# A change to a kernel

A Trainium2 kernel in raw Bass. Each change is traced through the code before it is run; then its result is given, and at the end why.

## The inputs

From the reference program:

~~~python
D_MODEL = 1024
BATCH = 1
SEQ = 512
DEPTH = 2
DEC_BATCH = 8
DEC_SEQ = 1
PAST_LEN = 2048
PAGE_SIZE = 128
N_A = DEPTH // 2
N_B = DEPTH - N_A
PLE_DIM = 256
EPS = 1e-6
GLA_HEADS = 4
GLA_DK = D_MODEL // 2
GLA_DV = D_MODEL
GLA_HK = GLA_DK // GLA_HEADS
GLA_HV = GLA_DV // GLA_HEADS
GATE_RANK = 16
GATE_NORM = 16.0
CHUNK = 64
GLA_IN = 2 * GLA_DK + 2 * GLA_DV + GATE_RANK
SB_HEADS = 16
SB_HD = D_MODEL // SB_HEADS
SB_WIDTH = SB_HEADS * SB_HD
Q_BLOCK = 128
SB_BIAS_INIT = -8.0
kernel_name = 'yoco_gla_stickbreaking_step'
_drawn_inputs = setup_inputs
def setup_inputs(seed: int = 0) -> dict:
    key = jax.random.key(seed)
    ks = jax.random.split(key, 24)
    n_pages = PAST_LEN // PAGE_SIZE
    n_pool = (DEC_BATCH * n_pages * 5) // 4
    def nrm(k, shape, scale=1.0):
        return jax.random.normal(k, shape, jnp.float32) * scale
    perm = jax.random.permutation(ks[5], n_pool)[:DEC_BATCH * n_pages]
    page_table = perm.reshape(DEC_BATCH, n_pages).astype(jnp.int32)
    return {
        'x_prompt': nrm(ks[0], (BATCH, SEQ, D_MODEL)),
        'x_sample': nrm(ks[1], (DEC_BATCH, DEC_SEQ, D_MODEL)),
        'state_gla': nrm(ks[2], (N_A, DEC_BATCH, GLA_HEADS, GLA_HK, GLA_HV), 0.3),
        'cache_k': nrm(ks[3], (n_pool, PAGE_SIZE, SB_HEADS, SB_HD)),
        'cache_v': nrm(ks[4], (n_pool, PAGE_SIZE, SB_HEADS, SB_HD)),
        'page_table': page_table,
        'p_prompt': nrm(ks[6], (DEPTH, BATCH, SEQ, PLE_DIM)),
        'p_sample': nrm(ks[7], (DEPTH, DEC_BATCH, DEC_SEQ, PLE_DIM)),
        'g_pre': 1.0 + nrm(ks[8], (DEPTH, D_MODEL), 0.05),
        'w_ple_gate': nrm(ks[9], (DEPTH, D_MODEL, D_MODEL), D_MODEL ** -0.5),
        'w_ple_up': nrm(ks[10], (DEPTH, PLE_DIM, D_MODEL), 0.5 * PLE_DIM ** -0.5),
        'g_ple': 1.0 + nrm(ks[11], (DEPTH, D_MODEL), 0.05),
        'gla_w_in': nrm(ks[12], (N_A, D_MODEL, GLA_IN), D_MODEL ** -0.5),
        'gla_w_gk2': nrm(ks[13], (N_A, GATE_RANK, GLA_DK), GATE_RANK ** -0.5),
        'gla_b_gk': nrm(ks[14], (N_A, GLA_DK), 0.1),
        'gla_g_out': 1.0 + nrm(ks[15], (N_A, GLA_HV), 0.05),
        'gla_w_out': nrm(ks[16], (N_A, GLA_DV, D_MODEL), 0.5 * GLA_DV ** -0.5),
        'g_kv': 1.0 + nrm(ks[17], (D_MODEL,), 0.05),
        'w_kv': nrm(ks[18], (D_MODEL, 2 * SB_WIDTH), D_MODEL ** -0.5),
        'sb_w_in': nrm(ks[19], (N_B, D_MODEL, 2 * SB_WIDTH), D_MODEL ** -0.5),
        'sb_bias': SB_BIAS_INIT + nrm(ks[22], (N_B, SB_HEADS), 0.3),
        'sb_w_out': nrm(ks[20], (N_B, SB_WIDTH, D_MODEL), 0.5 * SB_WIDTH ** -0.5),
        'g_final': 1.0 + nrm(ks[21], (D_MODEL,), 0.05),
    }
def setup_inputs(seed=0):
    import zlib
    import numpy as np
    out = dict(_drawn_inputs(seed))
    spreads = {}
    factors = {'cache_k': 8.0,
     'cache_v': 7.744,
     'g_ple': 8.0,
     'gla_g_out': 4.168,
     'sb_w_in': 8.0,
     'sb_bias': 8.0,
     'sb_w_out': 7.562}
    for name, (base, spread) in spreads.items():
        noise = np.random.default_rng([zlib.crc32(name.encode()), seed]).standard_normal(out[name].shape)
        drawn = base * np.exp(spread * noise) if base else spread * noise
        out[name] = __import__('jax').numpy.asarray(drawn.astype(out[name].dtype))
    for name, factor in factors.items():
        out[name] = (out[name] * factor).astype(out[name].dtype)
    return out
~~~

## The kernel

This version passes the check below. Parts that the changes do not touch are left out, as marked.

~~~python
import concourse.bass as bass
from concourse import mybir
from contextlib import ExitStack
F32 = mybir.dt.float32
F32R = mybir.dt.float32r
BF16 = mybir.dt.bfloat16
I32 = mybir.dt.int32
ALU = mybir.AluOpType
ACT = mybir.ActivationFunctionType
AX = mybir.AxisListType
P = 128
D = 1024
KT = D // P
NP_TOK = 512
NS = 8
T = NP_TOK + NS
H2 = T // 2
TB = NP_TOK // P
PLE = 256
EPS = 1e-6
GH, HK, HV = 4, 128, 256
# ... lines 22 to 32 left out
PHASES = {}
_j = _m = 0
for _name, _n, _per in (("gk", 2, 1), ("q", 4, 1), ("k", 4, 1), ("v", 8, 1), ("g", 8, 1), ("up0", 2, 4),
                        ("wo0", 8, 1), ("ple0", 8, 1), ("q1", 8, 1), ("g1", 8, 1), ("K", 8, 1), ("V", 8, 1),
                        ("up1", 2, 4), ("wo1", 8, 1), ("ple1", 8, 1)):
    PHASES[_name] = (_j, _n, _m)
# ... lines 39 to 41 left out
WITH_SAMPLES = ("g1", "K", "V", "up1", "wo1", "ple1")
# ... lines 43 to 45 left out
S_STAGES = (("qk", 8), ("v", 8), ("g", 8), ("wo", 8), ("up", 2), ("ple", 8), ("q1", 8))
S_BLOCKS = [(name, k) for name, n in S_STAGES for k in range(n)]
S_FIRST = {name: sum(n for _, n in S_STAGES[:i]) for i, (name, _) in enumerate(S_STAGES)}
S_DONE = {name: S_FIRST[name] + n for name, n in S_STAGES}
S_BANK = {"qk": 2, "v": 6, "g": 2, "wo": 5, "up": 6, "ple": 7, "q1": 5}
S_WIDE = S_FIRST["q1"]
NSB = len(S_BLOCKS)
PAGES_AT = {}
for _name, _c in (("v", (0, 0, 0, 1, 1, 1, 1, 1)), ("g", (1,) * 8), ("up0", (2, 2)), ("wo0", (2,) * 8), ("ple0", (2,) * 8),
                  ("q1", (3,) * 8), ("g1", (2,) * 8), ("K", (3,) * 8), ("V", (2,) * 8)):
# ... lines 56 to 59 left out
for _j in range(PHASES["up1"][0]):
    _n = min(NPAGES, _n + PAGES_AT.get(_j, 0))
    PAGES_THROUGH[_j] = _n
PAGES_THROUGH[PHASES["up1"][0] - 1] = NPAGES
# ... lines 64 to 67 left out
for _e, _s in enumerate(SLOT_OF):
# ... lines 69 to 100 left out
def query_job(b):
    if b < 2:
        return PHASES["v"][0] + 2
    return min(PHASES["up1"][0] - 1, 2 + next(j for j, n in PAGES_THROUGH.items() if n >= (b - 1) * NPG))
# ... lines 105 to 111 left out
        self.engine, self.sem, self.n = engine, sem, 0
# ... lines 113 to 120 left out
def build(nc, x_prompt, x_sample, state_gla, cache_k, cache_v, page_table, p_prompt, p_sample,
# ... lines 122 to 124 left out
    with ExitStack() as ctx:
# ... lines 126 to 138 left out
        hT = new("hT", [P, KT, T])
# ... lines 140 to 145 left out
        work = new("work", [P, 4, T])
        sqacc = new("sqacc", [P, T])
        rstd = new("rstd", [P, T])
        ident = new("ident", [P, P])
        ones = new("ones", [P, P])
# ... lines 151 to 171 left out
        xa_hi, xa_lo = new("xa_hi", [P, KT, T], F32R), new("xa_lo", [P, KT, T], F32R)
# ... lines 173 to 188 left out
        kmask = work[:, 2:4, :].rearrange("p a b -> p (a b)")[:, 0:NS * P].rearrange("p (b n) -> p b n", b=NS)
# ... lines 190 to 208 left out
        gE, gD = ([at(f"{n}{i}", [P, NP_TOK], F32, off_states + (2 * i + e) * size([P, NP_TOK])) for i in range(2)]
                  for e, n in enumerate(("gE", "gD")))
        end_gla = top[0]
        xin = at("xin", [P, TB, D], F32, off_phase)
# ... lines 213 to 215 left out
        up0T = [at(f"up0T{i}", [P, 4, NP_TOK], F32, o) for i, o in enumerate((off_phase + 2 * size([P, KT, T]), off_small))]
        oP = offA + size([P, KT, T])
        pin0 = at("pin0", [P, TB, PLE], F32, oP)
        pT_hi, pT_lo = (at(n, [P, 2, NP_TOK], F32R, oP + size([P, TB, PLE]) + i * size([P, 2, NP_TOK]))
                        for i, n in enumerate(("pT_hi", "pT_lo")))
        xb_hi, xb_lo = (at(n, [P, KT, T], F32R, offB + i * size([P, KT, T])) for i, n in enumerate(("xb_hi", "xb_lo")))
        top[0] = offA
        q1T = new("q1T", [P, KT, NP_TOK])
        K1T = new("K1T", [P, KT, T])
        assert top[0] <= off_phase
        top[0] = offB + 2 * size([P, KT, T])
        g1T = new("g1T", [P, KT, T])
# ... lines 228 to 233 left out
        up1T = at("up1T", [P, KT, T], F32, off_V1)
        pT1_hi, pT1_lo = (at(n, [P, 2, T], F32R, oP + i * size([P, 2, T])) for i, n in enumerate(("pT1_hi", "pT1_lo")))
# ... lines 236 to 247 left out
        pp = [ctx.enter_context(nc.psum_tensor(f"pp{i}", [P, 2, 512], F32)) for i in range(4)]
        bank = [pp[i // 2][:, i % 2, :] for i in range(8)]
# ... lines 250 to 254 left out
        def S(name):
            if name not in sems:
                sems[name] = ctx.enter_context(nc.semaphore(name))
            return sems[name]
        block = ctx.enter_context(nc.Block())
        def weight_pair_source(p):
            name = phase_of(2 * p)
            o = (2 * p - PHASES[name][0]) * P
            w, c0 = {"q": (gla_w_in[0], 0), "k": (gla_w_in[0], 512), "v": (gla_w_in[0], 1024),
                     "g": (gla_w_in[0], 2048), "wo0": (gla_w_out[0], 0), "ple0": (w_ple_gate[0], 0),
                     "q1": (sb_w_in[0], 0), "g1": (sb_w_in[0], D), "K": (w_kv, 0), "V": (w_kv, D),
# ... lines 266 to 276 left out
        def tokens_of(x_set):
            return T if x_set >= 3 else NP_TOK
# ... lines 279 to 295 left out
        def query_banks(b):
            return pp[3] if wide(query_job(b)) else pp[1]
        NARROW_QUERIES = sum(not wide(query_job(b)) for b in range(NS))
        @block.sync
        def _(sp):
# ... lines 301 to 317 left out
            def load_block(i):
                name, k = S_BLOCKS[i]
                w, c0 = {"qk": (gla_w_in[0], 0), "v": (gla_w_in[0], 1024), "g": (gla_w_in[0], 2048), "wo": (gla_w_out[0], 0),
                         "up": (w_ple_up[0], 0), "ple": (w_ple_gate[0], 0), "q1": (sb_w_in[0], 0)}[name]
# ... lines 322 to 365 left out
            sp.wait_ge(S("kv_ss"), 16 * 4)
# ... lines 367 to 370 left out
        def _(pool):
            own = Steps(pool, S("pool_steps"))
            own.then(nc.gpsimd.memset(ident[:], 0.0))
            nc.gpsimd.affine_select(out=ident[:], in_=ident[:], compare_op=ALU.not_equal, fill=1.0, base=0,
                                    pattern=[[-1, P]], channel_multiplier=1).then_inc(S("ident"), 1)
# ... lines 376 to 378 left out
            nc.gpsimd.memset(ones[:], 1.0)
            nc.gpsimd.memset(epsc[:], EPS)
            nc.gpsimd.memset(w_raw[:, 0, :], 0.0)
            own.wait()
            folds = fold[:].rearrange("p (g t) -> p g t", t=SW)
            for g in range(GH):
                own.did(nc.gpsimd.affine_select(out=m8[:], in_=m8[:], compare_op=ALU.not_equal, fill=1.0, base=-SW * g,
                                                pattern=[[-1, NS]], channel_multiplier=1))
                own.then(nc.gpsimd.affine_select(out=folds, in_=folds, compare_op=ALU.not_equal, fill=1.0, base=-SW * g,
                                                 pattern=[[0, GH], [-1, SW]], channel_multiplier=1))
            nc.gpsimd.affine_select(out=mb[:], in_=mb[:], compare_op=ALU.not_equal, fill=1.0, base=0,
                                    pattern=[[1, NS], [-1, SW]], channel_multiplier=0).then_inc(S("consts"), 1)
            pool.wait_ge(S("wgk_in"), 16)
            nc.gpsimd.tensor_copy(raw_pair(0)[:, :, 0:RANK], wgk[:]).then_inc(S("gk_raw"), 1)
            own.did(nc.gpsimd.memset(chmask[:], 1.0))
            own.did(nc.gpsimd.memset(attmask[:], 1.0))
            own.did(nc.gpsimd.memset(maskneg[:], NEG))
            own.wait()
            nc.gpsimd.tensor_copy(identb[:], ident[:])
            nc.gpsimd.affine_select(out=maskneg[:], in_=maskneg[:], compare_op=ALU.is_ge, fill=0.0, base=0,
                                    pattern=[[1, P]], channel_multiplier=-1)
            nc.gpsimd.memset(chmask[:, 0:NP_TOK:CH], 0.0)
# ... lines 401 to 420 stand in the diff
                        s = SLOT_OF[NSB + n]
                        pool.wait_ge(S("qb_in"), n // NPG + 1)
# ... lines 423 to 439 stand in the diff
            part = bmask.rearrange("p (h d) -> p h d", d=HD)
            own.then(nc.gpsimd.affine_select(out=part, in_=part, compare_op=ALU.not_equal, fill=1.0, base=0,
                                             pattern=[[1, SH], [0, HD]], channel_multiplier=-1))
            own.then(nc.gpsimd.affine_select(out=part, in_=part, compare_op=ALU.not_equal, fill=1.0, base=32,
                                             pattern=[[1, SH], [0, HD]], channel_multiplier=-1))
            own.then(nc.gpsimd.affine_select(out=part, in_=part, compare_op=ALU.not_equal, fill=1.0, base=64,
                                             pattern=[[1, SH], [0, HD]], channel_multiplier=-1))
            nc.gpsimd.affine_select(out=part, in_=part, compare_op=ALU.not_equal, fill=1.0, base=96,
# ... lines 448 to 455 stand in the diff
            def load_pair(p):
                if p >= NJOBS // 2:
                    return
                if p >= 2:
                    act.wait_ge(S("w_split"), 2 * (p - 1))
                src = (w_ple_up[int(phase_of(2 * p)[2])].rearrange("(k p) n -> p k n", p=P)
                       if phase_of(2 * p)[:2] == "up" else weight_pair_source(p))
                act.dma_start(raw_pair(p), src).then_inc(S(f"w_in{p % 2}"), 16)
            def split_hi(j):
                if j >= NJOBS:
                    return
                p = j // 2
                if p == 0:
                    act.wait_ge(S("gk_raw"), 1)
                else:
                    act.wait_ge(S(f"w_in{p % 2}"), 16 * ((p + 1) // 2))
                if j >= 2:
                    act.wait_ge(S("mm"), tiles_through(j - 2))
                if j == 3:
                    act.wait_ge(S("w_split"), 2)
                raw, hi, _ = split_views(j)
                nc.scalar.copy(hi, raw).then_inc(S("w_hi"), 1)
                if j % 2 == 0 and j:
                    load_pair(p + 1)
            def x_hi(n, src):
                g = x_gain(n)
                if g is None:
                    nc.scalar.copy(x_parts(n)[0], src).then_inc(S("x_hi"), 1)
                else:
# ... lines 485 to 494 stand in the diff
                    nc.scalar.activation(halves(rstd[:]), pp[3][:, :, 0:H2], ACT.Sqrt,
                                         bias=epsc[:], scale=1.0 / D).then_inc(S("r_sqrt"), 1)
            def sigmoid_tile(n, src, dst):
                nc.scalar.activation(dst, src, ACT.Sigmoid).then_inc(S("sigm"), 1)
            def s_square(i, src):
                nc.scalar.activation(sgS[:], src, ACT.Square, accum_out=ssq[:, i:i + 1]).then_inc(S("s_sq"), 1)
            def s_root(i, src, n):
                nc.scalar.activation(srt[:, i:i + 1], src, ACT.Sqrt, bias=epsc[:], scale=1.0 / n).then_inc(S("s_sqrt"), 1)
            act.dma_start(xin[:, :, :], x_prompt[0].rearrange("(b p) d -> p b d", p=P)).then_inc(S("x_in"), 16)
            act.dma_start(wgk[:, :, :], gla_w_in[0].rearrange("(k p) n -> p k n", p=P)[:, :, 3072:3072 + RANK]).then_inc(S("wgk_in"), 16)
            load_pair(1)
            act.wait_ge(S("consts"), 1)
            act.wait_ge(S("gcol_t"), 1)
            nc.scalar.copy(gcol[:], bank[7][:, 0:NVEC]).then_inc(S("gcol"), 1)
            act.wait_ge(S("xs_in"), 16 * 5)
            s_square(0, xs[:])
            act.wait_ge(S("bias_mm"), 1)
            s_root(0, sC[:, 320:321], D)
            nc.scalar.copy(biasbc[:], sC[:, 416:416 + SH])
            nc.scalar.activation(nbiasbc[:], sC[:, 416:416 + SH], ACT.Copy, scale=-1.0)
            nc.scalar.copy(biascol[:], sC[:, 432:433])
            nc.scalar.activation(nbiascol[:], sC[:, 432:433], ACT.Copy, scale=-1.0).then_inc(S("bias_out"), 1)
            for k in range(KT):
                act.wait_ge(S("x_T"), k + 1)
                x_hi(k, hT[:, k, 0:NP_TOK])
                square(k, hT[:, k, 0:NP_TOK])
# ... lines 521 to 600 left out
            def o_copies(h):
# ... lines 602 to 607 left out
                nc.scalar.activation(work[:, 0, 0:NP_TOK], bank[6], ACT.Square)
                nc.scalar.activation(work[:, 1, 0:NP_TOK], bank[7], ACT.Square).then_inc(S("o_out"), 1)
# ... lines 610 to 613 left out
            for u in range(8):
# ... lines 615 to 621 left out
                sigmoid_tile(u, gT[:, u, :], work[:, 2 + u % 2, 0:NP_TOK])
# ... lines 623 to 647 left out
            for u in range(8):
                j = PHASES["wo0"][0] + u
                split_hi(j + 1)
                act.wait_ge(S("evac"), tiles_through(j))
                x_hi(2 * KT + u, hT[:, u, 0:NP_TOK])
                square(KT + u, hT[:, u, 0:NP_TOK])
                queries_at(j)
            for u in range(8):
                j = PHASES["ple0"][0] + u
# ... lines 657 to 660 left out
                sigmoid_tile(8 + u, work[:, 2 + u % 2, 0:NP_TOK], work[:, 2 + u % 2, 0:NP_TOK])
                act.wait_ge(S("h_new"), u + 1)
                x_hi(3 * KT + u, hT[:, u, :])
                square(2 * KT + u, hT[:, u, :])
                queries_at(j)
            for u in range(8):
                j = PHASES["q1"][0] + u
# ... lines 668 to 671 left out
            def kv_tile(t):
# ... lines 673 to 678 left out
                if t % 4 == 0 and t:
                    act.wait_ge(S("kv_ss"), 16 * (t // 4))
                nc.scalar.copy(sqacc[0:NS, (t % 4) * P:(t % 4 + 1) * P], bank[5][0:NS, 0:P]).then_inc(S("kv_out"), 1)
# ... lines 682 to 685 left out
                if t % 4 == 3:
                    out = (k_sample if t < 8 else v_sample)[:, 0].rearrange("b h d -> b (h d)")
                    c0 = (u - 3) * P
                    act.dma_start(out[:, c0:c0 + 512], sqacc[0:NS, 0:512]).then_inc(S("kv_ss"), 16)
                if t == 15:
                    act.dma_start(v_prompt[0].rearrange("(b p) h d -> p b (h d)", p=P), V1[:, :, :]).then_inc(S("v_st"), 16)
            for i in range(24):
# ... lines 693 to 695 left out
                if i < 8:
# ... lines 697 to 699 left out
                    sigmoid_tile(16 + i, g1T[:, i, :], work[:, 2 + i % 2, :])
                if i == 7:
                    act.wait_ge(S("mm"), last_tile("g1"))
                    for k in range(KT):
                        x_hi(4 * KT + k, hT[:, k, :])
# ... lines 705 to 758 left out
            for c in range(2):
                act.wait_ge(S("pt"), 3 + c)
                nc.scalar.copy(pT1_hi[:, c, 0:NP_TOK], bank[4 + c])
                nc.scalar.copy(pT1_hi[:, c, NP_TOK:T], bank[(3, 6)[c]][:, 0:NS]).then_inc(S("pt_hi"), 1)
            act.wait_ge(S("v_used"), NPAGES // QUAD)
            split_hi(PHASES["up1"][0])
            split_hi(PHASES["up1"][0] + 1)
# ... lines 766 to 769 left out
            for u in range(8):
# ... lines 771 to 773 left out
                x_hi(6 * KT + u, hT[:, u, :])
                square(3 * KT + u, hT[:, u, :])
            for u in range(8):
# ... lines 777 to 781 left out
                sigmoid_tile(24 + u, work[:, 2 + u % 2, :], work[:, 2 + u % 2, :])
                act.wait_ge(S("h_new"), 8 + u + 1)
                square(4 * KT + u, hT[:, u, :])
# ... lines 785 to 790 left out
        def _(dve):
# ... lines 792 to 807 left out
            def product_of(j):
                m = tiles_through(j) - 1
                dve.wait_ge(S("mm"), m + 1)
                if wide(j):
                    return pp[m % 2][:, :, 0:H2], halves
# ... lines 813 to 816 left out
            def recip(i):
                dve.wait_ge(S("r_sqrt"), i + 1)
                t = NP_TOK if i < 2 else T
                own.then(nc.vector.reciprocal(rstd[:, 0:t], rstd[:, 0:t]))
            def s_recip(i):
                dve.wait_ge(S("s_sqrt"), i + 1)
                nc.vector.reciprocal(srstd[:, i:i + 1], srt[:, i:i + 1]).then_inc(S("s_rstd"), 1)
                dve.wait_ge(S("s_rstd"), i + 1)
            def s_stationary(dst, g0):
                gain = (gcol[:, g0:g0 + 2].unsqueeze(2).unsqueeze(3).to_broadcast([P, SV, GH, SW]) if g0 == GOUT else
                        gcol[:, g0:g0 + KT].rearrange("p (g v) -> p v g", v=SV).unsqueeze(3).to_broadcast([P, SV, GH, SW]))
                nc.vector.tensor_tensor(dst[:].rearrange("p v (g t) -> p v g t", g=GH), by_feature(sB[:, 0:HV]), gain,
                                        ALU.mult).then_inc(S("s_hs"), 1)
            nc.vector.memset(xs[:], 0.0).then_inc(S("s_zero"), 1)
            nc.vector.memset(psS[:], 0.0).then_inc(S("s_zero"), 1)
            dve.wait_ge(S("bias_in"), 16)
            nc.vector.tensor_copy(biasrow[0:1, SH:P].rearrange("o (b h) -> o b h", h=SH),
                                  biasrow[0:1, 0:SH].unsqueeze(1).to_broadcast([1, NS - 1, SH])).then_inc(S("bias_row"), 1)
            dve.wait_ge(S("gcol"), 1)
            dve.wait_ge(S("s_t"), 1)
            s_stationary(hsA, 0)
            nc.vector.tensor_copy(pTs[:], sB[:, HV:HV + 2 * SW].rearrange("p (c t) -> p c t", c=2)).then_inc(S("s_p"), 1)
            s_recip(0)
            for k in range(KT):
                dve.wait_ge(S("xt"), k + 1)
                nc.vector.tensor_copy(hT[:, k, 0:NP_TOK], bank[4 + k % 4]).then_inc(S("x_T"), 1)
                if k:
                    x_lo(k - 1, hT[:, k - 1, 0:NP_TOK])
            x_lo(KT - 1, hT[:, KT - 1, 0:NP_TOK])
            split_lo(0)
            split_lo(1)
            dve.wait_ge(S("s_lr"), 1)
            nc.vector.tensor_scalar(lrS[:], sB[0:SW, 336:336 + RANK], srstd[0:SW, 0:1], None, ALU.mult).then_inc(S("s_qk"), 1)
            dve.wait_ge(S("s_used"), S_DONE["qk"])
            rows = sA["qk"]
            nc.vector.tensor_scalar(qkS[:, 0:HK], rows[:, 0:HK], srstd[:, 0:1], HK ** -0.5, ALU.mult,
                                    ALU.mult).then_inc(S("s_qk"), 1)
            nc.vector.tensor_scalar(qkS[:, HK:2 * HK], rows[:, HK:2 * HK], srstd[:, 0:1], None, ALU.mult).then_inc(S("s_qk"), 1)
            dve.wait_ge(S("s_qk"), 3)
            nc.vector.tensor_tensor(kmask, qkS[:, HK:2 * HK].unsqueeze(1).to_broadcast([P, NS, HK]),
                                    m8[:].unsqueeze(2).to_broadcast([P, NS, HK]), ALU.mult).then_inc(S("s_kmask"), 1)
            recip(0)
            src, _ = product_of(0)
            nc.vector.tensor_tensor(sqacc[0:RANK, 0:NP_TOK], src[0:RANK], rstd[0:RANK, 0:NP_TOK], ALU.mult).then_inc(S("evac"), 1)
            split_lo(2)
            dve.wait_ge(S("s_t"), 2)
            nc.vector.tensor_copy(lrT[:], sB[0:RANK, 352:352 + SW]).then_inc(S("s_lrt"), 1)
            nc.vector.tensor_tensor(qmask[:], sB[:, 0:P].rearrange("p (h t) -> p h t", h=GH).unsqueeze(2).to_broadcast([P, GH, NS, SW]),
                                    mb[:].unsqueeze(1).to_broadcast([P, GH, NS, SW]), ALU.mult).then_inc(S("s_qmask"), 1)
            dve.wait_ge(S("s_gk"), 1)
            nc.vector.tensor_tensor(dzS[:], sC[:, 384:384 + GH * NS].rearrange("p (h b) -> p h b", h=GH),
                                    gcol[:, BGK:BGK + GH].unsqueeze(2).to_broadcast([P, GH, NS]), ALU.add).then_inc(S("s_dz"), 1)
# ... lines 869 to 876 left out
            def sample_states(b):
                dve.wait_ge(S("s_outer"), (b // 2 + 1) * 2 * GH)
                for h in range(GH):
                    n = b * GH + h
                    nc.vector.scalar_tensor_tensor(s0[:, n, :], s0[:, n, :], deS[:, h, b:b + 1],
                                                   bank[4 + h][:, b % 2 * HV:(b % 2 + 1) * HV], ALU.mult, ALU.add).then_inc(S("s_new"), 1)
            q_out(0)
            for h in range(GH):
                dve.wait_ge(S("gk_mm"), h + 1)
                nc.vector.tensor_scalar(gkT[:, h, :], bank[4 + h], gcol[:, BGK + h:BGK + h + 1], None, ALU.add).then_inc(S("gk_out"), 1)
# ... lines 887 to 905 left out
            nc.vector.tensor_tensor(xs[:], xs[:], sA["wo"], ALU.add).then_inc(S("s_h"), 1)
# ... lines 907 to 915 left out
            nc.vector.tensor_tensor(xs[:], xs[:], sgS[:], ALU.add).then_inc(S("s_h"), 1)
            split_lo(11)
            normed(PHASES["v"][0], work[:, 2, :])
            dve.wait_ge(S("s_t"), 5)
            s_stationary(hsB, 8)
            nc.vector.tensor_copy(hT[:, :, NP_TOK:T].rearrange("p (g v) t -> p v g t", v=SV),
                                  by_feature(sB[:, 0:HV])[:, :, :, 0:NS]).then_inc(S("s_h"), 1)
            s_recip(3)
            def score_pages(job):
                for n in pages_at(job):
# ... lines 926 to 932 left out
                    nc.vector.tensor_reduce(zall[:, n % NPG, b * SH:(b + 1) * SH], at.rearrange("p (h d) -> p h d", d=HD),
                                            AX.X, ALU.add).then_inc(S("k_used"), 1)
            def decays_sum(h):
# ... lines 936 to 940 left out
                own.then(nc.vector.tensor_tensor_scan(g, chmask[:], g, 0.0, ALU.mult, ALU.add))
# ... lines 942 to 950 left out
            for u in range(1, 8):
# ... lines 952 to 955 left out
                normed(j, work[:, 2 + u % 2, :])
                if u == 1:
                    dve.wait_ge(S("s_used"), S_DONE["q1"])
                    nc.vector.tensor_scalar(q1L[:], sA["q1"], srstd[:, 3:4], None, ALU.mult).then_inc(S("s_q1"), 1)
# ... lines 960 to 964 left out
            def state_steps(h):
# ... lines 966 to 968 left out
                for c in range(NCH):
# ... lines 970 to 974 left out
                    else:
                        dve.wait_ge(S("st_step"), h * NCH + c)
                        ins = nc.vector.scalar_tensor_tensor(states[:, c, :], states[:, c - 1, :],
                                                             dec[:, h, c:c + 1], kv, ALU.mult, ALU.add)
                    ins.then_inc(S("st_step"), 1)
            def gate_o(h):
# ... lines 981 to 985 left out
                for vt, o in enumerate((qT, kT)):
# ... lines 987 to 991 left out
            for u in range(8):
# ... lines 993 to 997 left out
                nc.vector.tensor_tensor(gT[:, u, :], gT[:, u, :], work[:, 2 + u % 2, 0:NP_TOK], ALU.mult).then_inc(S("silu"), 1)
# ... lines 999 to 1011 left out
            def up_tiles(j, dst):
                for c in range(4):
                    m = tiles_through(j) - 4 + c
                    dve.wait_ge(S("mm"), m + 1)
                    if wide(j):
                        ins = nc.vector.tensor_copy(halves(dst[c]), pp[m % 2][:, :, 0:H2])
# ... lines 1018 to 1033 left out
            def add_residual(j, u):
                src, like = product_of(j)
                nc.vector.tensor_tensor(like(hT[:, u, :]), src, like(hT[:, u, :]), ALU.add).then_inc(S("evac"), 1)
            def add_gated(j, u, up, n):
                t = T if wide(j) else NP_TOK
                g = work[:, 2 + u % 2, 0:t]
                normed(j, work[:, 2 + u % 2, :])
                dve.wait_ge(S("sigm"), n + 1)
                own.then(nc.vector.tensor_tensor(g, g, up, ALU.mult))
                nc.vector.tensor_tensor(hT[:, u, 0:t], hT[:, u, 0:t], g, ALU.add).then_inc(S("h_new"), 1)
            for u in range(8):
                j = PHASES["wo0"][0] + u
                split_lo(j + 1)
                add_residual(j, u)
                x_lo(2 * KT + u, hT[:, u, 0:NP_TOK])
                score_pages(j)
            for u in range(8):
                j = PHASES["ple0"][0] + u
# ... lines 1052 to 1055 left out
                x_lo(3 * KT + u, hT[:, u, :])
                score_pages(j)
            for u in range(8):
                j = PHASES["q1"][0] + u
# ... lines 1060 to 1064 left out
            for i in range(24):
# ... lines 1066 to 1069 left out
                if i < 8:
                    normed(j, g1T[:, u, :])
                    dve.wait_ge(S("sigm"), 16 + u + 1)
                    nc.vector.tensor_tensor(g1T[:, u, :], g1T[:, u, :], work[:, 2 + u % 2, :], ALU.mult).then_inc(S("silu"), 1)
                    if i == 7:
                        for k in range(KT):
                            x_lo(4 * KT + k, hT[:, k, :])
                elif i < 16:
                    normed(j, K1T[:, u, :])
                else:
                    if u >= 2:
                        dve.wait_ge(S("kv_t"), 8 + u - 1)
                    normed(j, work[:, 2 + u % 2, :])
# ... lines 1083 to 1087 left out
            def head_products(h):
                dve.wait_ge(S("sig_p"), h + 1)
                A, C = psig[h % 2], pcum[h % 2]
                for q in range(TB):
                    n, s = (q + 1) * P, SEG[q]
                    rev = C[:, s + n - 1:s - 1:-1] if s else C[:, n - 1::-1]
                    own.did(nc.vector.tensor_tensor_scan(rev, rev, ones[:, 0:1].to_broadcast([P, n]), 1.0,
# ... lines 1095 to 1104 left out
            def sample_rows(b):
# ... lines 1106 to 1108 left out
                nc.vector.tensor_tensor(ob.rearrange("p (t n) -> p t n", t=2), pp[3][:, :, :],
# ... lines 1110 to 1121 left out
            own.then(nc.vector.tensor_tensor_scan(scum[:, PAST - 1::-1], scum[:, PAST - 1::-1],
                                                  ones[:, 0:1].to_broadcast([P, PAST]), 1.0, ALU.mult, ALU.mult))
# ... lines 1124 to 1142 left out
            for c in range(2):
                dve.wait_ge(S("pt_hi"), 3 + c)
                embed_lo(pT1_hi[:, c, 0:NP_TOK], pT1_lo[:, c, 0:NP_TOK], bank[4 + c], False)
                embed_lo(pT1_hi[:, c, NP_TOK:T], pT1_lo[:, c, NP_TOK:T], bank[(3, 6)[c]][:, 0:NS], True)
            j = PHASES["up1"][0]
# ... lines 1148 to 1155 left out
            for u in range(8):
# ... lines 1157 to 1159 left out
                x_lo(6 * KT + u, hT[:, u, :])
# ... lines 1161 to 1167 left out
            for k in range(KT):
                if k >= 2:
                    dve.wait_ge(S("yt_t"), k - 1)
                nc.vector.scalar_tensor_tensor(work[:, 2 + k % 2, :], hT[:, k, :], gcol[:, GFINAL + k:GFINAL + k + 1],
                                               rstd[:], ALU.mult, ALU.mult).then_inc(S("y_t"), 1)
        @block.tensor
        def _(pe):
            pe.wait_ge(S("consts"), 1)
            pe.wait_ge(S("vec_in"), 96)
            nc.tensor.transpose(bank[7][:, 0:NVEC], vrows[:, :], ident[0:NVEC, 0:NVEC]).then_inc(S("gcol_t"), 1)
            def s_transposed(src):
                for v in range(SV):
                    last = nc.tensor.transpose(sB[:, v * P:(v + 1) * P], src[:, v * P:(v + 1) * P], ident[:])
# ... lines 1181 to 1185 left out
            def s_rows(name, hs):
                n = dict(S_STAGES)[name]
# ... lines 1188 to 1201 left out
            def product(j, x0, wait_x=False):
# ... lines 1203 to 1207 left out
                for k in range(KT):
# ... lines 1209 to 1211 left out
                    for w, x, first in ((wh, xh, True), (wh, xl, False), (wl, xh, False)):
                        if wide(j):
                            for t in range(2):
                                last = nc.tensor.matmul(pp[m % 2][:, t, 0:H2], w[:, k, :], x[:, t * H2:(t + 1) * H2],
                                                        start=(k == 0 and first), stop=(k == KT - 1 and w is wl))
                        else:
                            last = nc.tensor.matmul(bank[m % 2], w[:, k, :], x[:, 0:NP_TOK],
                                                    start=(k == 0 and first), stop=(k == KT - 1 and w is wl))
                last.then_inc(S("mm"), 1)
            def up_product(j, p_hi, p_lo, n):
                pe.wait_ge(S("w_split"), j + 1)
                pe.wait_ge(S("p_ready"), n)
                _, wh, wl = split_views(j)
                for c in range(4):
                    m = tiles_through(j) - 4 + c
                    pe.wait_ge(S("evac"), m - 1)
                    for k in range(2):
                        for w, x, first in ((wh, p_hi, True), (wh, p_lo, False), (wl, p_hi, False)):
                            if wide(j):
                                for t in range(2):
                                    last = nc.tensor.matmul(pp[m % 2][:, t, 0:H2], w[:, k, c * P:(c + 1) * P],
                                                            x[:, k, t * H2:(t + 1) * H2],
                                                            start=(k == 0 and first), stop=(k == 1 and w is wl))
                            else:
# ... lines 1236 to 1250 stand in the diff
                if samples:
                    last = nc.tensor.transpose(bank[5][0:NS, 0:P], src[:, NP_TOK:T], ident[:])
                last.then_inc(done, 1)
            def query_everywhere(b):
                if b:
                    pe.wait_ge(S("qb_in"), b)
                else:
                    pe.wait_ge(S("s_q1"), 1)
                    pe.wait_ge(S("s_sqrt"), 4)
                if query_banks(b) is pp[3]:
                    pe.wait_ge(S("r_sqrt"), 3)
                for g in range(GH):
                    last = nc.tensor.matmul(query_banks(b)[:, g // 2, (g % 2) * HV:(g % 2 + 1) * HV],
                                            ident[:, SW * g + b:SW * g + b + 1].to_broadcast([P, P]), q1L[:],
                                            start=True, stop=True)
                last.then_inc(S("qb_mm"), 1)
            def queries_at(j):
                for b in range(NS):
                    if query_job(b) == j:
                        query_everywhere(b)
            pe.wait_ge(S("xs_in"), 16 * 5)
            for c in range(2):
                nc.tensor.transpose(sB[:, HV + c * SW:HV + (c + 1) * SW], psS[:, c * P:(c + 1) * P], ident[0:SW, 0:SW])
            s_transposed(xs)
            s_sum(1)
            pe.wait_ge(S("bias_row"), 1)
            nc.tensor.matmul(sC[:, 416:416 + SH], ones[0:1, :], biasrow[0:1, 0:SH], start=True, stop=True)
            nc.tensor.matmul(sC[:, 432:433], biasrow[0:1, :], ones[0:1, 0:1], start=True, stop=True).then_inc(S("bias_mm"), 1)
            pe.wait_ge(S("x_in"), 16)
            pe.wait_ge(S("gcol"), 1)
            for k in range(KT):
                if k >= 4:
                    pe.wait_ge(S("x_T"), k - 3)
                for b in range(TB):
                    last = nc.tensor.transpose(bank[4 + k % 4][:, b * P:(b + 1) * P], xin[:, b, k * P:(k + 1) * P], ident[:])
                last.then_inc(S("xt"), 1)
            pe.wait_ge(S("s_hs"), 1)
            pe.wait_ge(S("s_p"), 1)
            pe.wait_ge(S("wgk_in"), 16)
            for k in range(KT):
                last = nc.tensor.matmul(sB[0:SW, 336:336 + RANK], hsA[:, k % SV, SW * (k // SV):SW * (k // SV + 1)], wgk[:, k, :],
                                        start=(k == 0), stop=(k == KT - 1))
# ... lines 1293 to 1300 stand in the diff
            pe.wait_ge(S("s_lrt"), 1)
            pe.wait_ge(S("w2_in"), 16)
            for h in range(GH):
                last = nc.tensor.matmul(sC[:, 384 + h * NS:384 + (h + 1) * NS], w2[:, h * P:(h + 1) * P], lrT[:, 0:NS],
                                        start=True, stop=True)
            last.then_inc(S("s_gk"), 1)
            pe.wait_ge(S("x_T"), KT)
            s_rows("v", hsA)
            product(PHASES["q"][0], 0)
            pe.wait_ge(S("evac"), 1)
            pe.wait_ge(S("s_v"), 1)
            for h in range(GH):
                nc.tensor.matmul(bank[4 + h], w2[:, h * P:(h + 1) * P], sqacc[0:RANK, 0:NP_TOK],
                                 start=True, stop=True).then_inc(S("gk_mm"), 1)
            def s_outer(b):
                if b == 0:
                    pe.wait_ge(S("s_kmask"), 1)
                    pe.wait_ge(S("s_v"), 1)
                    pe.wait_ge(S("gk_out"), GH)
                if b >= 2:
                    pe.wait_ge(S("s_new"), b // 2 * 2 * GH)
# ... lines 1322 to 1362 left out
            def v_tile(u):
# ... lines 1364 to 1366 left out
                token_major(work[:, 2 + u % 2, :], S("v_t"), samples=False)
            for u in range(1, 8):
                product(PHASES["v"][0] + u, 0)
                v_tile(u - 1)
                if u == 1:
                    pe.wait_ge(S("s_hs"), 4)
                    s_rows("q1", hsB)
                queries_at(PHASES["v"][0] + u)
            def gla_scores(h):
# ... lines 1376 to 1380 left out
                for b in range(TB):
                    last = nc.tensor.transpose(bank[4][:, b * P:(b + 1) * P], kT[:, h, b * P:(b + 1) * P], ident[:])
# ... lines 1383 to 1413 left out
            def gla_square_sum(h):
                pe.wait_ge(S("o_out"), h + 1)
                pe.wait_ge(S("kd_out"), min(h + 2, GH))
                for vt in range(2):
                    last = nc.tensor.matmul(bank[4], ones[:], work[:, vt, 0:NP_TOK], start=(vt == 0), stop=(vt == 1))
# ... lines 1419 to 1424 left out
                if u % 2 == 0:
                    if h:
                        gla_output(h - 1)
                    gla_scores(h)
                else:
                    if h:
                        gla_square_sum(h - 1)
                    gla_states(h)
                queries_at(PHASES["g"][0] + u)
            def embedded(pin, c, bk):
                for b in range(TB):
                    last = nc.tensor.transpose(bank[bk][:, b * P:(b + 1) * P], pin[:, b, c * P:(c + 1) * P], ident[:])
                return last
            gla_output(GH - 1)
            pe.wait_ge(S("p_in"), 16)
            embedded(pin0, 0, 5).then_inc(S("pt"), 1)
            gla_square_sum(GH - 1)
            pe.wait_ge(S("p_ready"), 1)
            embedded(pin0, 1, 5).then_inc(S("pt"), 1)
            for u in range(2):
                up_product(PHASES["up0"][0] + u, pT_hi, pT_lo, 2)
# ... lines 1446 to 1461 stand in the diff
                if t:
                    pe.wait_ge(S("kv_out"), t)
                token_major(K1T[:, t, :] if t < 8 else work[:, 2 + t % 2, :], S("kv_t"))
            pe.wait_ge(S("qb_in"), NARROW_QUERIES)
            for i in range(24):
                product(PHASES["g1"][0] + i, (4 if i >= 8 else 3) * KT, wait_x=(i == 8))
                queries_at(PHASES["g1"][0] + i)
                if i >= KV_LAG + 8:
                    kv_transposes(i - KV_LAG - 8)
            for t in range(16 - KV_LAG, 16):
                kv_transposes(t)
            def sample_scores_back(g):
                if g == 0:
                    pe.wait_ge(S("k_used"), NPAGES)
                    pe.wait_ge(S("qb_in"), NS)
                if g >= 2:
                    pe.wait_ge(S("s1_sig"), g - 1)
                for c in range(4):
                    last = nc.tensor.transpose(bank[6 + g % 2][:, c * P:(c + 1) * P], zall[:, g * 4 + c, :], ident[:])
                last.then_inc(S("z_t"), 1)
            def sample_weights_back(g):
# ... lines 1483 to 1486 left out
                for c in range(4):
                    j = g * 4 + c
                    last = nc.tensor.transpose(bank[6 + g % 2][:, c * P:(c + 1) * P], ssig[:, j * P:(j + 1) * P], ident[:])
# ... lines 1490 to 1505 left out
            def weights_back(h):
# ... lines 1507 to 1510 left out
                for kb in range(TB):
                    bk, c0 = AB[kb]
                    for q in range(kb, TB):
                        last = nc.tensor.transpose(bank[bk][:, c0 + (q - kb) * P:c0 + (q - kb + 1) * P],
                                                   psig[h % 2][:, PSEG[q] + kb * P:PSEG[q] + (kb + 1) * P], ident[:])
# ... lines 1516 to 1527 left out
            def value_quad(m0):
# ... lines 1529 to 1533 left out
                for t in range(2):
                    for g in range(QUAD):
                        c = (j0 + g) * P + b * SH
                        last = nc.tensor.matmul(pp[3][32 * g:32 * g + 32, t, :], zs[:, c:c + 32],
# ... lines 1538 to 1540 left out
            def sample_features(b):
                pe.wait_ge(S("ob"), b + 1)
                for i in range(KT):
                    last = nc.tensor.matmul(bank[6][:, i:i + 1], ob[:, i * P:(i + 1) * P], ones[:, 0:1], start=True, stop=True)
# ... lines 1545 to 1567 left out
            for h in range(EARLY + 2, SH):
                if h + 1 < SH:
                    scores(h + 1)
                todo = halves_at(h)
                for s in todo:
                    if s and s % 2 == 0:
                        sample_features(s // 2 - 1)
                    for m in range(s * NPG // 2, (s + 1) * NPG // 2, QUAD):
                        value_quad(m)
                    if s == todo[0]:
                        weights_back(h)
                values(h)
            sample_features(NS - 1)
            pe.wait_ge(S("so1_used"), NS)
            pe.wait_ge(S("p1_in"), 32)
            pe.wait_ge(S("u1_out"), KT)
            for c in range(2):
                embedded(pin1, c, 4 + c)
                nc.tensor.transpose(bank[(3, 6)[c]][:, 0:NS], ps1[:, c * P:(c + 1) * P],
                                    ident[0:NS, 0:NS]).then_inc(S("pt"), 1)
            for u in range(2):
# ... lines 1589 to 1599 stand in the diff
                    pe.wait_ge(S("y_out"), k - 1)
                src = work[:, 2 + k % 2, :]
                for b in range(TB):
                    nc.tensor.transpose(bank[4 + k % 2][:, b * P:(b + 1) * P], src[:, b * P:(b + 1) * P], ident[:])
                nc.tensor.transpose(bank[6 + k % 2][0:NS, 0:P], src[:, NP_TOK:T], ident[:]).then_inc(S("yt_t"), 1)
KV_LAG = 1
_INS = ['x_prompt', 'x_sample', 'state_gla', 'cache_k', 'cache_v', 'page_table', 'p_prompt', 'p_sample',
        'g_pre', 'w_ple_gate', 'w_ple_up', 'g_ple', 'gla_w_in', 'gla_w_gk2', 'gla_b_gk', 'gla_g_out', 'gla_w_out',
        'g_kv', 'w_kv', 'sb_w_in', 'sb_bias', 'sb_w_out', 'g_final']
_OUTS = [(1, 512, 1024), (8, 1, 1024), (1, 1, 4, 128, 256), (1, 8, 4, 128, 256),
         (1, 512, 16, 64), (1, 512, 16, 64), (8, 1, 16, 64), (8, 1, 16, 64)]
def kernel(**inputs):
    import numpy as _np
    import concourse.bacc as _bacc
    from concourse import mybir as _mybir
    from concourse.bass_utils import run_bass_kernel_spmd as _run
    nc = _bacc.Bacc("TRN2", target_bir_lowering=False, num_devices=1)
    arrays, args = {}, []
    for name in _INS:
        a = _np.ascontiguousarray(inputs[name])
        arrays[f"in_{name}_dram"] = a
        args.append(nc.dram_tensor(f"in_{name}_dram", a.shape, _mybir.dt.from_np(a.dtype), kind="ExternalInput").ap())
    for i, shape in enumerate(_OUTS):
# ... lines 1623 to 1626 left out
~~~

## The check

Each version is built for the chip and then run in the instruction-level simulator with its race detector on. The run must end, and the outputs must be finite and agree with the reference within bounds. A version can fail by a data race, a semaphore race, a deadlock, NaN or inf, wrong values, a read of memory that it has not written, or a refusal by the build. The simulator fills memory that was never written with NaN and refuses most reads of bytes that still belong to an earlier tile.

## Change 1, to the kernel above

~~~diff
--- before.py
+++ after.py
@@ -401,20 +401,6 @@
             own.then(nc.gpsimd.memset(attmask[0:CH, CH:P], 0.0))
             nc.gpsimd.affine_select(out=attmask[:], in_=attmask[:], compare_op=ALU.is_ge, fill=0.0, base=0,
                                     pattern=[[1, P]], channel_multiplier=-1).then_inc(S("masks"), 1)
-            def sum_squares(n):
-                t = NP_TOK if n < 2 * KT else T
-                pool.wait_ge(S("sq"), n + 1)
-                if n % KT == 0:
-                    if n:
-                        pool.wait_ge(S("ss_mm"), n // KT)
-                    if n == KT:
-                        pool.wait_ge(S("gk_mm"), GH)
-                    if n == 3 * KT:
-                        pool.wait_ge(S("kv_ss"), 64)
-                    nc.gpsimd.tensor_copy(sqacc[:, 0:t], work[:, n % 2, 0:t]).then_inc(S("sq_added"), 1)
-                else:
-                    pool.wait_ge(S("sq_added"), n)
-                    nc.gpsimd.tensor_tensor(sqacc[:, 0:t], sqacc[:, 0:t], work[:, n % 2, 0:t], ALU.add).then_inc(S("sq_added"), 1)
             def multiply_pages(job):
                 for n in pages_at(job):
                     if on_pool(n):
@@ -423,17 +409,11 @@
                         pool.wait_ge(S(f"slot_in{s}"), 16 * SLOT_TURN[NSB + n])
                         nc.gpsimd.tensor_tensor(slot[s][:], slot[s][:], qb[:, (n // NPG) % 2, :],
                                                 ALU.mult).then_inc(S("k_mul_pool"), 1)
-            for n in range(KT):
-                sum_squares(n)
             pool.wait_ge(S("s_used"), S_WIDE)
             nc.gpsimd.memset(attT[:], 0.0).then_inc(S("att_zero"), 1)
             for j in range(PHASES["v"][0], PHASES["wo0"][0]):
                 multiply_pages(j)
-            for i, name in enumerate(("wo0", "ple0")):
-                for u in range(8):
-                    sum_squares((1 + i) * KT + u)
-                    multiply_pages(PHASES[name][0] + u)
-            for j in range(PHASES["q1"][0], PHASES["up1"][0]):
+            for j in range(PHASES["wo0"][0], PHASES["up1"][0]):
                 multiply_pages(j)
             pool.wait_ge(S("k_used"), NPAGES)
             own.then(nc.gpsimd.memset(bmask, 0.0))
@@ -448,8 +428,6 @@
                                     pattern=[[1, SH], [0, HD]], channel_multiplier=-1).then_inc(S("bmask"), 1)
             pool.wait_ge(S("z_t"), 4)
             nc.gpsimd.memset(zs[:, NPG * P:ZW], 0.0).then_inc(S("zs_pad"), 1)
-            for n in range(3 * KT, 5 * KT):
-                sum_squares(n)
         @block.scalar
         def _(act):
             own = Steps(act, S("act_steps"))
@@ -485,10 +463,10 @@
                     nc.scalar.activation(x_parts(n)[0], src, ACT.Copy, scale=g).then_inc(S("x_hi"), 1)
             def square(n, src):
                 if n >= 2:
-                    act.wait_ge(S("sq_added"), n - 1)
+                    act.wait_ge(S("sq_summed"), n - 1)
                 nc.scalar.activation(work[:, n % 2, 0:tokens_of((0, 2, 3, 5, 6)[n // KT])], src, ACT.Square).then_inc(S("sq"), 1)
             def rms(i):
-                act.wait_ge(S("ss_mm"), i + 1)
+                act.wait_ge(S("sq_summed"), KT * (i + 1))
                 if i < 2:
                     nc.scalar.activation(rstd[:, 0:NP_TOK], bank[7], ACT.Sqrt, bias=epsc[:], scale=1.0 / D).then_inc(S("r_sqrt"), 1)
                 else:
@@ -1236,15 +1214,18 @@
                                 last = nc.tensor.matmul(bank[m % 2], w[:, k, c * P:(c + 1) * P], x[:, k, :],
                                                         start=(k == 0 and first), stop=(k == 1 and w is wl))
                     last.then_inc(S("mm"), 1)
-            def square_sum(i):
-                pe.wait_ge(S("sq_added"), KT * (i + 1))
+            def add_squares(i, k):
+                n = i * KT + k
+                pe.wait_ge(S("sq"), n + 1)
+                if i and k == 0:
+                    pe.wait_ge(S("r_sqrt"), i)
+                sq, flags = work[:, n % 2, :], dict(start=(k == 0), stop=(k == KT - 1))
                 if i < 2:
-                    nc.tensor.matmul(bank[7], ones[:], sqacc[:, 0:NP_TOK], start=True, stop=True).then_inc(S("ss_mm"), 1)
+                    nc.tensor.matmul(bank[7], ones[:], sq[:, 0:NP_TOK], **flags).then_inc(S("sq_summed"), 1)
                     return
                 for t in range(2):
-                    last = nc.tensor.matmul(pp[3][:, t, 0:H2], ones[:], sqacc[:, t * H2:(t + 1) * H2],
-                                            start=True, stop=True)
-                last.then_inc(S("ss_mm"), 1)
+                    last = nc.tensor.matmul(pp[3][:, t, 0:H2], ones[:], sq[:, t * H2:(t + 1) * H2], **flags)
+                last.then_inc(S("sq_summed"), 1)
             def token_major(src, done, samples=True):
                 for b in range(TB):
                     last = nc.tensor.transpose(bank[4][:, b * P:(b + 1) * P], src[:, b * P:(b + 1) * P], ident[:])
@@ -1293,8 +1274,9 @@
             last.then_inc(S("s_lr"), 1)
             pe.wait_ge(S("bias_out"), 1)
             s_rows("qk", hsA)
+            for k in range(KT):
+                add_squares(0, k)
             product(0, 0, wait_x=True)
-            square_sum(0)
             pe.wait_ge(S("s_qk"), 3)
             nc.tensor.transpose(sB[:, 0:P], qkS[:, 0:P], ident[:])
             nc.tensor.transpose(sB[0:RANK, 352:352 + SW], lrS[:], ident[0:SW, 0:SW]).then_inc(S("s_t"), 1)
@@ -1446,16 +1428,20 @@
                 queries_at(PHASES["up0"][0] + u)
             for u in range(8):
                 product(PHASES["wo0"][0] + u, KT, wait_x=(u == 0))
+                if u:
+                    add_squares(1, u - 1)
                 queries_at(PHASES["wo0"][0] + u)
             for u in range(8):
                 product(PHASES["ple0"][0] + u, 2 * KT, wait_x=(u == 0))
                 if u == 0:
-                    square_sum(1)
+                    add_squares(1, KT - 1)
+                else:
+                    add_squares(2, u - 1)
                 queries_at(PHASES["ple0"][0] + u)
             for u in range(8):
                 product(PHASES["q1"][0] + u, 3 * KT, wait_x=(u == 0))
                 if u == 0:
-                    square_sum(2)
+                    add_squares(2, KT - 1)
                 queries_at(PHASES["q1"][0] + u)
             def kv_transposes(t):
                 pe.wait_ge(S("evac"), PHASES["K"][2] + t + 1)
@@ -1589,11 +1575,15 @@
                 up_product(PHASES["up1"][0] + u, pT1_hi, pT1_lo, 4)
             for u in range(8):
                 product(PHASES["wo1"][0] + u, 5 * KT, wait_x=(u == 0))
+                if u:
+                    add_squares(3, u - 1)
             for u in range(8):
                 product(PHASES["ple1"][0] + u, 6 * KT, wait_x=(u == 0))
                 if u == 0:
-                    square_sum(3)
-            square_sum(4)
+                    add_squares(3, KT - 1)
+                else:
+                    add_squares(4, u - 1)
+            add_squares(4, KT - 1)
             for k in range(KT):
                 pe.wait_ge(S("y_t"), k + 1)
                 if k >= 2:
~~~

### Trace

1. Hunks in order.
- Pool loses `sum_squares`: its waits (`sq`, `ss_mm`, `gk_mm`, `kv_ss`, `sq_added`) and its writes of `sqacc`, with its three call sites. The `multiply_pages` loops are joined.
- ACT `square` and `rms` now wait on `sq_summed` in place of `sq_added` and `ss_mm`.
- PE `square_sum(i)` becomes `add_squares(i, k)`. It accumulates eight matmuls in `bank[7]` (i < 2) or `pp[3]` (banks 6 and 7), reading `work[:, n % 2, :]`.
- The calls move: `add_squares(0, 0..7)` sits before `product(0, 0, wait_x=True)`. The others trail the wo0/ple0/q1 and wo1/ple1 products by one tile.

2. The Pool removal. Who depended on its waits? The `gk_mm` and `kv_ss` waits guarded Pool overwrites of `sqacc`. The remaining printed writers of `sqacc` are DVE (`sqacc[0:RANK, 0:NP_TOK]`, read by the gk matmuls) and ACT in `kv_tile`, which keeps its own `kv_ss` wait at t % 4 == 0. No sum is read from `sqacc` any more. This closes.

3. Counters. `add_squares` increments `sq_summed` once per (i, k), so the value is 8(i+1) after a group. `rms(i)` waits for `KT * (i + 1)`, which matches. `square(n)` waits for n-1, meaning sums 0..n-2 are done, and it overwrites `work[:, n % 2]`, last read, among these sums, by sum n-2. The reuse distance is right for n = 2 (wait 1), n = 17 (wait 16) and n = 39 (wait 38).

4. Can the lag deadlock? In wo0, ACT trip u first does `split_hi(j + 1)`, then waits for `evac`, then `square(8 + u)` needs `sq_summed` 7 + u, that is `add_squares(1, u - 2)`, issued after product u-1. That product's weights were split on trip u-2, so ACT is not needed again. The last trip, u = 7, needs 14, supplied after product 6. `add_squares(1, 7)` follows ple0's first product, whose weights were split at wo0 u = 7, and `rms(1)` needs 16. For i = 2 in ple0, `add_squares(2, u - 1)` needs `sq` 16 + u, from ACT trip u-1. No cycle appears in the printed lines. For i = 0, ACT's loop needs only `x_T` and `sq_summed`, and PE needs only `sq`, so it advances.

5. Accumulation groups. `start=(k == 0)` clears the whole 2 KiB bank's bits on the written quadrants, per the Trainium skill's PSUM page, so another start in bank 7 between k = 0 and k = 7 would break the sum. For i = 1, the printed users between are narrow products in banks 0/1 and queries, where `query_banks` gives `pp[1]` unless wide. For i = 2, ple0 and q1 are not in `WITH_SAMPLES`, so queries stay in `pp[1]`. The first wide query waits for `r_sqrt` 3. For i = 3 and 4, products use `pp[0]`/`pp[1]`. For i >= 2, each group's region is one bank per t (260 columns of 512). This closes.

6. Earlier readers of the bank at the start of each later group. The line `if i and k == 0: pe.wait_ge(S("r_sqrt"), i)` covers ACT's Sqrt of the previous sum. For i = 1, the gla use of banks 6 and 7 precedes `product(PHASES["wo0"][0], KT, wait_x=True)`, whose inputs are the gated outputs. For i = 3, ACT and DVE readers of `bank[6]` feed `p_ready` 4, awaited by `up_product`. For i = 4, `r_sqrt` 4 is awaited.

7. Group i = 0 gets no such wait. Who used bank 7 before? PE's `for k in range(KT)` transposes x into `bank[4 + k % 4]`, so k = 3 and k = 7 land in bank 7. DVE reads them with `nc.vector.tensor_copy(hT[:, k, 0:NP_TOK], bank[4 + k % 4]).then_inc(S("x_T"), 1)`. PE's guard `pe.wait_ge(S("x_T"), k - 3)` reaches 4 at k = 7: the k = 3 copy is done, but the k = 7 copy is not awaited.

8. Does anything later on PE order the k = 7 copy before `add_squares(0, 0)`? PE then waits for `s_hs` 1 and `s_p` 1, both incremented by DVE before its copy loop. `wgk_in` is a DMA. `bias_out` is incremented by ACT before its own x loop. `s_rows("qk", hsA)` has body lines left out; its operands are weight slots and `hsA`, and it writes bank 2. A later explicit `pe.wait_ge(S("x_T"), KT)` stands before `s_rows("v", hsA)`, whose bank 6 also held transposes, so `x_T` is awaited at the call site there rather than being evident from `s_rows`.

9. `add_squares(0, 0)` itself: n = 0, waits `sq` >= 1. ACT increments `sq` to 1 after `square(0)`, which followed `x_T` >= 1. So the established fact is that copy k = 0 is finished, not copy k = 7. `matmul(bank[7], ..., start=True)` then writes all 512 columns while DVE may not yet have begun to read bank 7 for k = 7. DVE has `x_lo` work between copies, which lengthens the gap.

10. Do the later trips heal it? `add_squares(0, 7)` needs `sq` 8, hence `x_T` 8, but k = 0..6 write earlier. `square(1)` needs only `x_T` 2, and so on; none before k = 7 requires the last copy. In the old order, `square_sum(0)` waited for `sq_added` 8, which implied all eight squares and so all eight copies. That implication went with the removed block. The PSUM page also reports that a TensorE write against a VectorE read of one bank and quadrant raises a collision.

11. The remaining new access: PE reads `work` rows written by ACT, ordered by `sq`. Both matmul operands are fp32 in SBUF and the output is fp32 PSUM, which is legal.

12. Weighing. One fault stands: the bank 7 write of the first sum against DVE's copy of transpose k = 7, with no ordering in the printed lines. Wrong values in `hT[:, 7]` could follow, but an unordered PE write and DVE read would be met first by the race detector. The residual doubt is the unprinted `s_rows` body and the slot loads it may await. The forecast is a data race.

Verdict before the run: it fails with a data race (chance of passing: 9 in 100).

### Result

The version failed with a data race.

~~~text
PsumBankConflict: PSUM bank conflict (core 0): DVE READ(pp3) and the earlier PE WRITE(pp3) both use PSUM bank 7, partitions 0-31, and nothing orders them: the earlier instruction is PE instruction #85 and engine DVE is only synchronized with PE instructions through #83.
Prior Instruction I-7316 :  PE Matmult wait:S[sq]>=5 out=[dt.float32@pp3_set+512:[[1024, 128], [1, 512]]] in=[dt.float32@work_55_set:[[2080, 128], [1, 512]], dt.float32@ones_59_set:[[128, 128], [1, 128]]] start_tensor_calc=False stop_tensor_calc=False tile_size=(128, 128) tile_position=(0, 0)  update:S[sq_summed]++1
Current Instruction I-5713 : DVE TensorCopy wait:S[xt]>=8 out=[dt.float32@hT_49_set+3640:[[4160, 128], [1, 512]]] in=[dt.float32@pp3_set+512:[[1024, 128], [1, 512]]]  update:S[x_T]++1
~~~

## Trying a fix

Steps 7 to 10 found this: PE's `sq` >= 5 matmul (k = 4) writes bank 7 before DVE's `xt` >= 8 copy. A bare PE wait on `x_T` 8 would likely deadlock through `square(2)`, `x_hi(3)` and `x_lo(3)`; every `x_hi` must precede the squares.

~~~diff
--- before.py
+++ after.py
@@ -496,4 +496,5 @@
                 act.wait_ge(S("x_T"), k + 1)
                 x_hi(k, hT[:, k, 0:NP_TOK])
+            for k in range(KT):
                 square(k, hT[:, k, 0:NP_TOK])
             split_hi(0)
~~~

ACT now passes `x_T` 8 before `square(0)`, so PE's wait for `sq` 1 orders every bank 7 write of the first sum after DVE's last copy. The `x_hi` copies no longer wait for `sq_summed`, so DVE can finish its loop; counts and `work` reuse stay the same. The risks are left-out lines after the ACT loop and a later bank 7 conflict, perhaps around group 1, that this stop hid. Chance of passing: 84 in 100.

The patched version passed the check.

The run confirms that hoisting all eight `x_hi` copies clears the conflict without deadlock; it was not run on a chip. "every `x_hi` must precede the squares" is too strong: copy 7 follows `x_lo(5)`, so likely only `x_hi(0)` to `x_hi(5)` matter, and that rests on the left-out `x_lo` body. The patch cures the fault and keeps the accumulated sums, but gives up interleaving the first squares with the x copies.

## Why change 1 failed

The rule is that a write into a bank and quadrant must follow the last reader's completion, not the first's; an accumulation's first matmul is already such a write. Before the change, the single matmul of `square_sum(0)` waited for `sq_added` 8, which implied all eight copies.

A chip could be harmed: the PSUM page has a TensorE write against a VectorE read of one bank and quadrant raise a collision, and the start could overwrite uncopied data.

The trace in hindsight. Steps 7 to 10 decided it, and they hold. Step 12 named the sum of group 0 as the writer, and the message names that group's fifth matmul, `add_squares(0, 4)`. Step 5 holds for the products of i = 3 and 4: wide products use `pp[m % 2]`, and the value and feature matmuls in `pp[3]` are issued before those groups start. Steps 4, 6 and 8 rested partly on left-out lines, such as the body of `s_rows`; the result settles that nothing there ordered the copy for the named pair. The patched version keeps the lagged sums of groups 1 to 4 and passed, so the deadlock question of step 4 is settled for them in the simulator.

To carry over. When a sum that waited for a whole loop becomes per-trip accumulation in a bank and quadrant that loop also used, check that the first write, not the last, waits for the last reader of that bank and quadrant.
